# A change to a kernel

A Trainium2 kernel in Tile for eight cores. Each change is traced through the code before it is run; then its result is given, and at the end why.

## The inputs

From the reference program:

~~~python
D_MODEL = 1024
BATCH = 1
SEQ = 512
DEPTH = 2
CHUNK = 64
SC_WIDTH = D_MODEL // 2
SC_KERNEL = 3
GLA_HEADS = 4
GLA_DK = D_MODEL // 2 // GLA_HEADS
GLA_DV = D_MODEL // GLA_HEADS
GLA_RANK = 16
GLA_GATE_NORM = 16.0
CF_KERNEL = 31
MLP_HIDDEN = 4 * D_MODEL
EPS = 1e-6
GLA_KEY = GLA_HEADS * GLA_DK
GLA_VAL = GLA_HEADS * GLA_DV
AB_SPLIT = (SC_WIDTH, SC_WIDTH, SC_WIDTH, GLA_KEY, GLA_KEY, GLA_VAL, GLA_VAL, GLA_RANK)
AB_IN = sum(AB_SPLIT)
AB_MIX = SC_WIDTH + GLA_VAL
kernel_name = "hybrid_shortconv_gla_conformer_trunk"
_drawn_inputs = setup_float32
def setup_float32(seed: int = 0) -> dict:
    key = jax.random.key(0)
    ks = iter(jax.random.split(key, 32))
    ne = (DEPTH + 1) // 2
    no = DEPTH // 2
    D = D_MODEL
    def nrm(shape, scale):
        return jax.random.normal(next(ks), shape, jnp.float32) * scale
    def gain(shape):
        return 1.0 + nrm(shape, 0.02)
    return {
        "x": nrm((BATCH, SEQ, D), 1.0),
        "norm_mix_pre": gain((DEPTH, D)),
        "norm_mix_post": gain((DEPTH, D)),
        "norm_mlp_pre": gain((DEPTH, D)),
        "norm_mlp_post": gain((DEPTH, D)),
        "ab_w_in": nrm((ne, D, AB_IN), D ** -0.5),
        "gla_w_gk2": nrm((ne, GLA_RANK, GLA_KEY), GLA_RANK ** -0.5),
        "gla_b_gk2": nrm((ne, GLA_KEY), 0.01),
        "sc_w_conv": nrm((ne, SC_KERNEL, SC_WIDTH), SC_KERNEL ** -0.5),
        "gla_norm_g": gain((ne, GLA_DV)),
        "ab_w_out": nrm((ne, AB_MIX, D), AB_MIX ** -0.5),
        "cf_w_pw1": nrm((no, D, 2 * D), D ** -0.5),
        "cf_b_pw1": nrm((no, 2 * D), 0.01),
        "cf_w_dw": nrm((no, CF_KERNEL, D), CF_KERNEL ** -0.5),
        "cf_b_dw": nrm((no, D), 0.01),
        "cf_ln_g": gain((no, D)),
        "cf_ln_b": nrm((no, D), 0.01),
        "cf_w_pw2": nrm((no, D, D), D ** -0.5),
        "cf_b_pw2": nrm((no, D), 0.01),
        "mlp_w1": nrm((DEPTH, D, MLP_HIDDEN), D ** -0.5),
        "mlp_w2": nrm((DEPTH, MLP_HIDDEN, D), MLP_HIDDEN ** -0.5),
    }
def setup_float32(seed=0):
    import zlib
    import numpy as np
    out = dict(_drawn_inputs(seed))
    spreads = {}
    factors = {'norm_mix_post': 2.914,
     'norm_mlp_pre': 3.347,
     'norm_mlp_post': 10.866,
     'gla_b_gk2': 8.0,
     'gla_norm_g': 5.177,
     'cf_b_pw1': 8.0,
     'cf_b_dw': 5.486,
     'cf_ln_g': 24.762,
     'cf_ln_b': 49.831,
     'cf_b_pw2': 35.471}
    for name, (base, spread) in spreads.items():
        noise = np.random.default_rng([zlib.crc32(name.encode()), seed]).standard_normal(out[name].shape)
        drawn = base * np.exp(spread * noise) if base else spread * noise
        out[name] = __import__('jax').numpy.asarray(drawn.astype(out[name].dtype))
    for name, factor in factors.items():
        out[name] = (out[name] * factor).astype(out[name].dtype)
    return out
def setup_inputs():
    return {k: jnp.asarray(v).astype(jnp.bfloat16) for k, v in setup_float32(0).items()}
~~~

## The kernel

This version passes the check below. Lines that stand in the diff are not repeated here, as marked.

~~~python
import numpy as np
import concourse.tile as tile
import concourse.bass as bass
from concourse import mybir
BF = mybir.dt.bfloat16
F32 = mybir.dt.float32
A = mybir.ActivationFunctionType
Op = mybir.AluOpType
ALL = [list(range(8))]
EPS = 1e-6
def input_shard_spec():
    m = ("core_a", "core_b", "hbm")
    return {
        "mlp_w1": (None, None, m),
        "mlp_w2": (None, m, None),
        "cf_w_dw": (None, None, m),
        "cf_b_dw": (None, m),
    }
def kernel(tc, ins, outs):
    nc = tc.nc
    V, S, P, T = nc.vector, nc.scalar, nc.gpsimd, nc.tensor
    out = outs[0]
# ... lines 23 to 38 stand in the diff
    tri_d = nc.inline_tensor(tri_np)
    import contextlib
    with contextlib.ExitStack() as st:
        sb = st.enter_context(tc.sbuf_pool(name="sb", bufs=1))
# ... lines 43 to 138 stand in the diff
        hn = tl("hn", [128, 2, 1024])
        hh = tl("hh", [2, 1024])
        hT = tl("hT", [128, 8, 258])
        for q in range(2):
            S.activation(junk[:], xt[:, q], A.Square, accum_out=ssq[:, q:q + 1])
            S.activation(rs[:, q:q + 1], ssq[:, q:q + 1], A.Ln, scale=1.0 / 1024, bias=eps[:])
            S.activation(rs[:, q:q + 1], rs[:, q:q + 1], A.Exp, scale=-0.5)
            V.tensor_scalar(out=hn[:, q], in0=xt[:, q], scalar1=rs[:, q:q + 1], scalar2=None, op0=Op.mult)
# ... lines 147 to 153 stand in the diff
        V.tensor_scalar(out=hh[:], in0=xh[:], scalar1=rs[0:2, 2:3], scalar2=flags[0:2, 0:1], op0=Op.mult, op1=Op.mult)
# ... lines 155 to 161 stand in the diff
            o = ps[0:n, 0:cols]
            for k in range(8):
                T.matmul(o, lhsT=w[:, k, c0:c0 + n], rhs=(hr if rhs is None else rhs)[:, k], start=(k == 0), stop=(k == 7))
            return o
        lr_ps = proj(w_lr, 0, 16)
        lrT = tl("lrT", [16, 256])
        S.copy(lrT[:], lr_ps)
# ... lines 169 to 175 stand in the diff
        S.activation(t1[:], t1[:], A.Ln, bias=1.0)
        V.scalar_tensor_tensor(out=xg[:], in0=xg[:], scalar=0.0, in1=t1[:], op0=Op.min, op1=Op.subtract)
        Bc = tl("Bc", [128, 256], F32)
        V.tensor_tensor_scan(out=Bc[:], data0=cmask[:], data1=xg[:], initial=0.0, op0=Op.mult, op1=Op.add)
        Bv = Bc[:].rearrange("p (c s i) -> p c s i", c=4, s=4)
        Bs = Bc[:].rearrange("p (m i) -> p m i", i=16)
        ref = tl("ref", [128, 16], F32)
        V.tensor_copy(ref[:], Bs[:, :, 7])
        D = tl("D", [128, 256], F32)
        V.tensor_tensor(out=D[:].rearrange("p (m i) -> p m i", i=16), in0=Bs, in1=ref[:].unsqueeze(2).broadcast_to([128, 16, 16]), op=Op.subtract)
        Eq = tl("Eq", [128, 256], F32)
        S.activation(Eq[:], D[:], A.Exp, scale=1.0 / 16)
        Ek = tl("Ek", [128, 256], F32)
        S.activation(Ek[:], D[:], A.Exp, scale=-1.0 / 16)
        refc = ref[:].rearrange("p (c s) -> p c s", c=4)
        blast = Bv[:, :, 3, 15]
        er = tl("er", [128, 16], F32)
        S.activation(er[:], ref[:], A.Exp, scale=1.0 / 16)
        el = tl("el", [128, 16], F32)
        V.tensor_tensor(out=el[:].rearrange("p (c s) -> p c s", c=4), in0=blast.unsqueeze(2).broadcast_to([128, 4, 4]), in1=refc, op=Op.subtract)
        S.activation(el[:], el[:], A.Exp, scale=1.0 / 16)
        ec = tl("ec", [128, 4], F32)
        S.activation(ec[:], blast, A.Exp, scale=1.0 / 16)
        pre = tl("pre", [128, 4], F32)
        V.memset(pre[:, 0:1], 1.0)
        for c in range(1, 4):
            V.tensor_tensor(out=pre[:, c:c + 1], in0=pre[:, c - 1:c], in1=ec[:, c - 1:c], op=Op.mult)
        dfac = tl("dfac", [128, 4, 4, 4], F32)
        for s in range(4):
            V.tensor_tensor(out=dfac[:, :, s, 0:s + 1], in0=refc[:, :, s:s + 1].broadcast_to([128, 4, s + 1]), in1=refc[:, :, 0:s + 1], op=Op.subtract)
            S.activation(dfac[:, :, s, 0:s + 1], dfac[:, :, s, 0:s + 1], A.Exp, scale=1.0 / 16)
# ... lines 207 to 228 stand in the diff
        kdp = px.tile([128, 2, 128], BF, name="sm")
        for tb in range(2):
            T.transpose(kdp[:, tb], kd[:, tb * 128:(tb + 1) * 128], ident[:])
        kdT = tl("kdT", [128, 2, 128])
        V.tensor_copy(kdT[:], kdp[:])
        Sf = tl("Sf", [128, 4, 256], F32)
        Sb = tl("Sb", [128, 4, 256])
        for c in range(4):
            u_ps = mm_bank()
            pb = (c % 2) * 64
            T.matmul(u_ps[:, 0:256], lhsT=kdT[pb:pb + 64, c // 2], rhs=vsb[pb:pb + 64, c // 2], start=True, stop=True)
            if c == 0:
                V.tensor_copy(Sf[:, 0], u_ps[:, 0:256])
            else:
                V.scalar_tensor_tensor(out=Sf[:, c], in0=Sf[:, c - 1], scalar=ec[:, c:c + 1], in1=u_ps[:, 0:256], op0=Op.mult, op1=Op.add)
            S.copy(Sb[:, c], Sf[:, c])
        Srx = tl("Srx", [128, 8, 256])
# ... lines 246 to 251 stand in the diff
            for s in range(4):
                T.matmul(at_ps[pb:pb + 64, c // 2, s * 16:(s + 1) * 16], lhsT=KK[:, s, c], rhs=qq[:, c * 64 + s * 16:c * 64 + (s + 1) * 16], start=True, stop=True)
        for h in range(2):
            hp = slice(h * 64, h * 64 + 64)
            V.tensor_tensor(out=at[hp, :, hp], in0=at_ps[hp], in1=tri[hp].unsqueeze(1).broadcast_to([64, 2, 64]), op=Op.mult)
        sx = proj(w_sx, rhs=hT, cols=258)
        sxs = tl("sxs", [128, 258], F32)
        S.copy(sxs[:], sx)
        sc = proj(w_sc, rhs=hT, cols=258)
# ... lines 261 to 272 stand in the diff
            g_ps = proj(w_g, b * 128)
            gb = sg[:, b]
            V.tensor_scalar(out=gb, in0=g_ps, scalar1=-40.0, scalar2=None, op0=Op.max)
            S.activation(sgt[:, b], gb, A.Exp, scale=-1.0)
# ... lines 277 to 303 stand in the diff
        orr = tl("orr", [128, 256], F32)
# ... lines 305 to 456 stand in the diff
~~~

## The check

Each version is built for the chip and then run in the instruction-level simulator with its race detector on. The run must end, and the outputs must be finite and agree with the reference within bounds. A version can fail by a data race, a semaphore race, a deadlock, NaN or inf, wrong values, a read of memory that it has not written, or a refusal by the build. The simulator fills memory that was never written with NaN and refuses most reads of bytes that still belong to an earlier tile. Tile gives a tile its slot at its first write; tiles of one tag take their slots in the order in which the code first writes them, while other ready work may be reordered; a deadlock over slots is found when the kernel is built.

## Change 1, to the kernel above

~~~diff
--- before.py
+++ after.py
@@ -23,16 +23,13 @@
     pid = nc.sync.partition_id()
     half = pid // 4
     j = pid % 4
+    ahalf = nc.scalar.partition_id() // 4
     vpid = nc.vector.partition_id()
-    vhalf = vpid // 4
     vj = vpid % 4
     flags_np = np.zeros((8, 128, 2), np.float32)
     flags_np[4:, :, 0] = 1.0
     flags_d = nc.inline_tensor(flags_np)
     ident_d = nc.inline_tensor(np.eye(128, dtype=np.float32))
-    cmask_np = np.ones((128, 256), np.float32)
-    cmask_np[:, ::64] = 0.0
-    cmask_d = nc.inline_tensor(cmask_np)
     tri_np = np.zeros((128, 64), np.float32)
     for p in range(128):
         tri_np[p, (p % 64):] = 1.0
@@ -43,96 +40,119 @@
         pm = st.enter_context(tc.psum_pool(name="pm", bufs=4))
         px = st.enter_context(tc.psum_pool(name="px", bufs=2))
         py = st.enter_context(tc.psum_pool(name="py", bufs=1))
-        alias = {"hf1": "hf", "hf2": "hf", "hf3": "hf", "oall": "w_p2", "diag": "w_o", "hn": "u", "xt": "rsrc00", "Sf": "rdst00",
-                 "rsrc10": "rsrc00", "rsrc11": "rsrc01", "rdst10": "rdst00", "rdst11": "rdst01"}
+        alias = {"hf0_1": "hf0_0", "hf0_2": "hf0_0", "hf1_1": "hf1_0", "hf1_2": "hf1_0", "oall0": "w_p2", "hn": "u", "xt": "rsrc0", "Sf": "rdst0"}
         def tl(name, shape, dt=BF):
             return sb.tile(shape, dt, name=alias.get(name, name))
         def mm_bank(name="mm"):
             return pm.tile([128, 512], F32, name="mm")
         S.preload_act_table_set("natural_log_exp_and_others")
+        L = nc.sync
+        G = nc.gpsimd
         xt = tl("xt", [128, 2, 1024])
-        for q in range(2):
-            nc.sync.dma_start(out=xt[:, q], in_=ins["x"][0, bass.ds(half * 256 + q * 128, 128), :])
+        L.dma_start(out=xt[:, 0], in_=ins["x"][0, bass.ds(half * 256, 128), :])
+        S.dma_start(out=xt[:, 1], in_=ins["x"][0, bass.ds(ahalf * 256 + 128, 128), :])
+        identf = tl("identf", [128, 128], F32)
+        G.dma_start(out=identf[:], in_=ident_d[:])
+        vrA = tl("vrA", [16, 128])
+        G.memset(vrA[:], 0.0)
+        G.dma_start(out=vrA[0:8, :], in_=ins["norm_mix_pre"][0:1, :].rearrange("l (c p) -> (l c) p", p=128))
         xh = tl("xh", [2, 1024])
-        nc.sync.dma_start(out=xh[:], in_=ins["x"][0, 254:256, :])
-        identf = tl("identf", [128, 128], F32)
-        S.dma_start(out=identf[:], in_=ident_d[:])
-        flags = tl("flags", [128, 2], F32)
-        vr = tl("vr", [128, 128])
-        for n, (nm, r0) in enumerate((("norm_mix_pre", 0), ("norm_mix_post", 16), ("norm_mlp_pre", 32), ("norm_mlp_post", 48))):
-            S.dma_start(out=vr[r0:r0 + 16, :], in_=ins[nm][:, :].rearrange("l (c p) -> (l c) p", p=128))
-        for nm, r0, r in (("cf_ln_g", 64, 8), ("cf_ln_b", 72, 8), ("cf_b_pw2", 80, 8), ("gla_norm_g", 88, 2)):
-            S.dma_start(out=vr[r0:r0 + r, :], in_=ins[nm][:, :].rearrange("l (c p) -> (l c) p", p=128))
+        L.dma_start(out=xh[:], in_=ins["x"][0, 254:256, :])
         w_in = ins["ab_w_in"][0]
         def wcols(name, off, n, mul):
             t = tl(name, [128, 8, n])
-            nc.sync.dma_start(out=t[:], in_=w_in[:, bass.ds(j * mul + off, n)].rearrange("(k p) c -> p k c", p=128))
+            L.dma_start(out=t[:], in_=w_in[:, bass.ds(j * mul + off, n)].rearrange("(k p) c -> p k c", p=128))
             return t
+        w_lr = tl("w_lr", [128, 8, 16])
+        L.dma_start(out=w_lr[:], in_=w_in[:, 4608:4624].rearrange("(k p) c -> p k c", p=128))
+        wgk2 = tl("wgk2", [16, 128])
+        L.dma_start(out=wgk2[:], in_=ins["gla_w_gk2"][0, :, bass.ds(j * 128, 128)])
+        L.dma_start(out=vrA[8:9, :], in_=ins["gla_b_gk2"][0:1, bass.ds(j * 128, 128)])
         w_k = wcols("w_k", 2048, 128, 128)
-        w_lr = tl("w_lr", [128, 8, 16])
-        nc.sync.dma_start(out=w_lr[:], in_=w_in[:, 4608:4624].rearrange("(k p) c -> p k c", p=128))
-        wgk2 = tl("wgk2", [16, 128])
-        nc.sync.dma_start(out=wgk2[:], in_=ins["gla_w_gk2"][0, :, bass.ds(j * 128, 128)])
-        nc.sync.dma_start(out=vr[90:91, :], in_=ins["gla_b_gk2"][0:1, bass.ds(j * 128, 128)])
-        nc.sync.dma_start(out=vr[91:94, :], in_=ins["sc_w_conv"][0, :, bass.ds(j * 128, 128)])
-        nc.sync.dma_start(out=vr[94:95, :], in_=ins["cf_b_pw1"][0:1, bass.ds(pid * 128, 128)])
-        nc.sync.dma_start(out=vr[95:96, :], in_=ins["cf_b_pw1"][0:1, bass.ds(pid * 128 + 1024, 128)])
-        S.dma_start(out=vr[96:97, :], in_=ins["cf_b_dw"][:, :])
-        S.dma_start(out=vr[97:128, :], in_=ins["cf_w_dw"][0])
-        nc.sync.dma_start(out=flags[:], in_=flags_d[bass.ds(pid, 1)].rearrange("a p f -> (a p) f"))
+        w_v = wcols("w_v", 2560, 256, 256)
         w_q = wcols("w_q", 1536, 128, 128)
-        w_v = wcols("w_v", 2560, 256, 256)
+        vr = tl("vr", [128, 128])
+        flags = tl("flags", [128, 2], F32)
+        L.dma_start(out=flags[:], in_=flags_d[bass.ds(pid, 1)].rearrange("a p f -> (a p) f"))
         w_g = wcols("w_g", 3584, 256, 256)
         w_sx = wcols("w_sx", 0, 128, 128)
         w_sc = wcols("w_sc", 1024, 128, 128)
         w_sb = wcols("w_sb", 512, 128, 128)
-        cmask = tl("cmask", [128, 256], F32)
-        S.dma_start(out=cmask[:], in_=cmask_d[:])
+        L.dma_start(out=vr[91:94, :], in_=ins["sc_w_conv"][0, :, bass.ds(j * 128, 128)])
+        L.dma_start(out=vr[94:95, :], in_=ins["cf_b_pw1"][0:1, bass.ds(pid * 128, 128)])
+        L.dma_start(out=vr[95:96, :], in_=ins["cf_b_pw1"][0:1, bass.ds(pid * 128 + 1024, 128)])
         tri = tl("tri", [128, 64], F32)
-        S.dma_start(out=tri[:], in_=tri_d[:])
+        G.dma_start(out=tri[:], in_=tri_d[:])
+        for nm, r0 in (("norm_mix_pre", 0), ("norm_mix_post", 16), ("norm_mlp_pre", 32), ("norm_mlp_post", 48)):
+            G.dma_start(out=vr[r0:r0 + 16, :], in_=ins[nm][:, :].rearrange("l (c p) -> (l c) p", p=128))
+        for nm, r0, r in (("cf_ln_g", 64, 8), ("cf_ln_b", 72, 8), ("cf_b_pw2", 80, 8), ("gla_norm_g", 88, 2), ("gla_b_gk2", 90, 1)):
+            src = ins[nm][:, 0:128 * r]
+            G.dma_start(out=vr[r0:r0 + r, :], in_=src.rearrange("l (c p) -> (l c) p", p=128))
+        G.dma_start(out=vr[96:97, :], in_=ins["cf_b_dw"][:, :])
+        G.dma_start(out=vr[97:128, :], in_=ins["cf_w_dw"][0])
+        bp2 = tl("bp2", [1, 1024])
+        G.dma_start(out=bp2[:], in_=ins["cf_b_pw2"][:, :])
+        w_o = tl("w_o", [128, 3, 1024])
+        L.dma_start(out=w_o[:, 0], in_=ins["ab_w_out"][0, bass.ds(j * 128, 128), :])
+        L.dma_start(out=w_o[:, 1:3], in_=ins["ab_w_out"][0, bass.ds(j * 256 + 512, 256), :].rearrange("(k p) c -> p k c", p=128))
         xr = tl("xr", [64, 1024])
-        nc.sync.dma_start(out=xr[:], in_=ins["x"][0, bass.ds(pid * 64, 64), :])
-        w_o = tl("w_o", [128, 12, 1024])
-        for k in range(0, 12, 2):
-            nc.sync.dma_start(out=w_o[:, k:k + 2], in_=ins["ab_w_out"][0, k * 128:(k + 2) * 128].rearrange("(k p) c -> p k c", p=128))
-        w1, w2 = [], []
-        def load_mlp(l):
-            a = tl(f"w1_{l}", [128, 8, 512])
-            b = tl(f"w2_{l}", [128, 4, 1024])
+        for h in range(2):
+            L.dma_start(out=xr[h * 32:h * 32 + 32], in_=ins["x"][0, bass.ds(pid * 32 + h * 256, 32), :])
+        def gate(t, src):
+            if src is not None:
+                V.tensor_copy(t, src)
+        w1 = [tl(f"w1_{l}", [128, 8, 512]) for l in range(2)]
+        w2 = [tl(f"w2_{l}", [128, 4, 1024]) for l in range(2)]
+        w_p1 = tl("w_p1", [128, 2, 8, 128])
+        w_p2 = tl("w_p2", [128, 8, 1024])
+        def load_w1(l, src=None):
             for k in range(0, 8, 4):
-                nc.sync.dma_start(out=a[:, k:k + 4], in_=ins["mlp_w1"][l, k * 128:(k + 4) * 128].rearrange("(k p) c -> p k c", p=128))
+                gate(w1[l][0:1, k, 0:1], src)
+                L.dma_start(out=w1[l][:, k:k + 4], in_=ins["mlp_w1"][l, k * 128:(k + 4) * 128].rearrange("(k p) c -> p k c", p=128))
+        def load_w2(l, src=None):
             for k in range(0, 4, 2):
-                nc.sync.dma_start(out=b[:, k:k + 2], in_=ins["mlp_w2"][l, k * 128:(k + 2) * 128].rearrange("(k p) c -> p k c", p=128))
-            w1.append(a)
-            w2.append(b)
-        load_mlp(0)
-        w_p1 = tl("w_p1", [128, 2, 8, 128])
-        for h in range(2):
-            nc.sync.dma_start(out=w_p1[:, h], in_=ins["cf_w_pw1"][0, :, bass.ds(pid * 128 + h * 1024, 128)].rearrange("(k p) c -> p k c", p=128))
-        w_p2 = tl("w_p2", [128, 8, 1024])
-        for k in range(0, 8, 2):
-            nc.sync.dma_start(out=w_p2[:, k:k + 2], in_=ins["cf_w_pw2"][0, k * 128:(k + 2) * 128].rearrange("(k p) c -> p k c", p=128))
-        load_mlp(1)
+                gate(w2[l][0:1, k, 0:1], src)
+                L.dma_start(out=w2[l][:, k:k + 2], in_=ins["mlp_w2"][l, k * 128:(k + 2) * 128].rearrange("(k p) c -> p k c", p=128))
+        def load_p1(src):
+            for h in range(2):
+                gate(w_p1[0:1, h, 0, 0:1], src)
+                L.dma_start(out=w_p1[:, h], in_=ins["cf_w_pw1"][0, :, bass.ds(pid * 128 + h * 1024, 128)].rearrange("(k p) c -> p k c", p=128))
+        def load_p2(src):
+            for k in range(0, 8, 2):
+                gate(w_p2[0:1, k, 0:1], src)
+                L.dma_start(out=w_p2[:, k:k + 2], in_=ins["cf_w_pw2"][0, k * 128:(k + 2) * 128].rearrange("(k p) c -> p k c", p=128))
+        load_w1(0)
         ident = tl("ident", [128, 128])
         V.tensor_copy(ident[:], identf[:])
         onesd = tl("onesd", [128, 128])
         V.memset(onesd[:], 1.0 / 1024)
         ones256 = tl("ones256", [128, 128])
         V.memset(ones256[:], 1.0 / 256)
+        ones1 = tl("ones1", [1, 64])
+        V.memset(ones1[:], 1.0)
+        eps = tl("eps", [128, 1], F32)
+        V.memset(eps[:], EPS)
+        cmask = tl("cmask", [128, 256], F32)
+        V.memset(cmask[:], 1.0)
+        V.memset(cmask[:].rearrange("p (c i) -> p c i", i=64)[:, :, 0:1], 0.0)
         KK = tl("KK", [128, 4, 4, 64])
-        P.memset(KK[:], 0.0)
+        V.memset(KK[:], 0.0)
         at = tl("at", [128, 2, 128])
-        P.memset(at[:], 0.0)
+        V.memset(at[:], 0.0)
         up = tl("up", [128, 30 + 512])
-        P.memset(up[:, 0:30], 0.0)
+        V.memset(up[:, 0:30], 0.0)
+        vpa = px.tile([128, 16], BF, name="sm")
+        T.transpose(vpa[:], vrA[:], ident[0:16, 0:16])
+        veca = tl("veca", [128, 16], F32)
+        V.tensor_copy(veca[:], vpa[:])
         vps = px.tile([128, 128], BF, name="sm")
         T.transpose(vps[:], vr[:], ident[:])
         vec = tl("vec", [128, 128], F32)
         V.tensor_copy(vec[:], vps[:])
         def bc(col, n=8, w=64):
             return vec[:, col:col + n].unsqueeze(2).broadcast_to([128, n, w])
-        eps = tl("eps", [128, 1], F32)
-        V.memset(eps[:], EPS)
+        def bca(w):
+            return veca[:, 0:8].unsqueeze(2).broadcast_to([128, 8, w])
         junk = tl("junk", [128, 1024])
         ssq = tl("ssq", [128, 3], F32)
         rs = tl("rs", [128, 3], F32)
@@ -147,7 +167,7 @@
             tp = px.tile([128, 8, 128], BF, name="sm")
             for k in range(8):
                 T.transpose(tp[:, k], hn[:, q, k * 128:(k + 1) * 128], ident[:])
-            V.tensor_tensor(out=hT[:, :, 2 + q * 128:2 + (q + 1) * 128], in0=tp[:], in1=bc(0, 8, 128), op=Op.mult)
+            V.tensor_tensor(out=hT[:, :, 2 + q * 128:2 + (q + 1) * 128], in0=tp[:], in1=bca(128), op=Op.mult)
         S.activation(junk[0:2], xh[:], A.Square, accum_out=ssq[0:2, 2:3])
         S.activation(rs[0:2, 2:3], ssq[0:2, 2:3], A.Ln, scale=1.0 / 1024, bias=eps[0:2])
         S.activation(rs[0:2, 2:3], rs[0:2, 2:3], A.Exp, scale=-0.5)
@@ -155,7 +175,7 @@
         tph = px.tile([128, 8, 2], BF, name="sm")
         for k in range(8):
             T.transpose(tph[:, k], hh[:, k * 128:(k + 1) * 128], ident[0:2, 0:2])
-        V.tensor_tensor(out=hT[:, :, 0:2], in0=tph[:], in1=bc(0, 8, 2), op=Op.mult)
+        V.tensor_tensor(out=hT[:, :, 0:2], in0=tph[:], in1=bca(2), op=Op.mult)
         hr = hT[:, :, 2:258]
         def proj(w, c0=0, n=128, rhs=None, cols=256):
             ps = mm_bank()
@@ -169,7 +189,7 @@
         gk_ps = mm_bank()
         T.matmul(gk_ps[:, 0:256], lhsT=wgk2[:], rhs=lrT[:], start=True, stop=True)
         xg = tl("xg", [128, 256], F32)
-        V.tensor_scalar(out=xg[:], in0=gk_ps[:, 0:256], scalar1=vec[:, 90:91], scalar2=-160.0, op0=Op.add, op1=Op.max)
+        V.tensor_scalar(out=xg[:], in0=gk_ps[:, 0:256], scalar1=veca[:, 8:9], scalar2=-160.0, op0=Op.add, op1=Op.max)
         t1 = tl("t1", [128, 256], F32)
         S.activation(t1[:], xg[:], A.Abs)
         S.activation(t1[:], t1[:], A.Exp, scale=-1.0)
@@ -207,22 +227,12 @@
         k_ps = proj(w_k)
         kk = tl("kk", [128, 256])
         V.tensor_tensor(out=kk[:], in0=k_ps, in1=Ek[:], op=Op.mult)
-        q_ps = proj(w_q)
-        qq = tl("qq", [128, 256])
-        V.scalar_tensor_tensor(out=qq[:], in0=q_ps, scalar=float(128 ** -0.5), in1=Eq[:], op0=Op.mult, op1=Op.mult)
         vsb = tl("vsb", [128, 2, 256])
         for tb in range(2):
             v_ps = mm_bank()
             for k in range(8):
                 T.matmul(v_ps[:, 0:256], lhsT=hr[:, k, tb * 128:(tb + 1) * 128], rhs=w_v[:, k], start=(k == 0), stop=(k == 7))
             S.copy(vsb[:, tb], v_ps[:, 0:256])
-        kk4 = kk[:].rearrange("p (c s i) -> p c s i", c=4, s=4)
-        for s in range(4):
-            V.tensor_tensor(out=KK[:, s, :, 0:16 * (s + 1)].rearrange("p c (s i) -> p c s i", i=16), in0=kk4[:, :, 0:s + 1],
-                            in1=dfac[:, :, s, 0:s + 1].unsqueeze(3).broadcast_to([128, 4, s + 1, 16]), op=Op.mult)
-        qb = tl("qb", [128, 256])
-        V.tensor_tensor(out=qb[:].rearrange("p (m i) -> p m i", i=16), in0=qq[:].rearrange("p (m i) -> p m i", i=16),
-                        in1=er[:].unsqueeze(2).broadcast_to([128, 16, 16]), op=Op.mult)
         kd = tl("kd", [128, 256])
         V.tensor_tensor(out=kd[:].rearrange("p (m i) -> p m i", i=16), in0=kk[:].rearrange("p (m i) -> p m i", i=16),
                         in1=el[:].unsqueeze(2).broadcast_to([128, 16, 16]), op=Op.mult)
@@ -246,6 +256,16 @@
         with tc.collective(replica_groups=ALL, shared_outs=[Srx[:]], sems=1) as cc:
             inc = cc.remote_dma_broadcast_einops(Srx[:], Sb[:, 3], remote_sem=cc.sems[0], repeat="R p f -> S p R f")
             cc.wait_inc(cc.sems[0], inc, acquire=[Srx[:]])
+        q_ps = proj(w_q)
+        qq = tl("qq", [128, 256])
+        V.scalar_tensor_tensor(out=qq[:], in0=q_ps, scalar=float(128 ** -0.5), in1=Eq[:], op0=Op.mult, op1=Op.mult)
+        kk4 = kk[:].rearrange("p (c s i) -> p c s i", c=4, s=4)
+        for s in range(4):
+            V.tensor_tensor(out=KK[:, s, :, 0:16 * (s + 1)].rearrange("p c (s i) -> p c s i", i=16), in0=kk4[:, :, 0:s + 1],
+                            in1=dfac[:, :, s, 0:s + 1].unsqueeze(3).broadcast_to([128, 4, s + 1, 16]), op=Op.mult)
+        qb = tl("qb", [128, 256])
+        V.tensor_tensor(out=qb[:].rearrange("p (m i) -> p m i", i=16), in0=qq[:].rearrange("p (m i) -> p m i", i=16),
+                        in1=er[:].unsqueeze(2).broadcast_to([128, 16, 16]), op=Op.mult)
         at_ps = px.tile([128, 2, 64], F32, name="sm")
         for c in range(4):
             pb = (c % 2) * 64
@@ -261,12 +281,12 @@
         cx = tl("cx", [128, 258], F32)
         V.tensor_tensor(out=cx[:], in0=sc, in1=sxs[:], op=Op.mult)
         sbp = proj(w_sb)
-        ys = tl("ys", [128, 8, 3, 64])
+        ys = tl("ys", [128, 3, 256])
         ya = tl("ya", [128, 256], F32)
         V.tensor_scalar(out=ya[:], in0=cx[:, 0:256], scalar1=vec[:, 91:92], scalar2=None, op0=Op.mult)
         V.scalar_tensor_tensor(out=ya[:], in0=cx[:, 1:257], scalar=vec[:, 92:93], in1=ya[:], op0=Op.mult, op1=Op.add)
         V.scalar_tensor_tensor(out=ya[:], in0=cx[:, 2:258], scalar=vec[:, 93:94], in1=ya[:], op0=Op.mult, op1=Op.add)
-        V.tensor_tensor(out=ys[:, 0:4, 0], in0=ya[:].rearrange("p (s t) -> p s t", s=4), in1=sbp.rearrange("p (s t) -> p s t", s=4), op=Op.mult)
+        V.tensor_tensor(out=ys[:, 0], in0=ya[:], in1=sbp, op=Op.mult)
         sg = tl("sg", [128, 2, 256], F32)
         sgt = tl("sgt", [128, 2, 256], F32)
         for b in range(2):
@@ -277,27 +297,24 @@
             S.activation(sgt[:, b], sgt[:, b], A.Ln, bias=1.0)
             S.activation(sgt[:, b], sgt[:, b], A.Exp, scale=-1.0)
             V.scalar_tensor_tensor(out=gb, in0=gb, scalar=vec[:, 88 + b:89 + b], in1=sgt[:, b], op0=Op.mult, op1=Op.mult)
-        of = tl("of", [128, 2, 256], F32)
-        for b in range(2):
-            o_ps = mm_bank()
-            for tb in range(2):
-                T.matmul(o_ps[:, tb * 128:(tb + 1) * 128], lhsT=vsb[:, tb, b * 128:(b + 1) * 128], rhs=at[:, tb], start=True, stop=False, skip_group_check=True)
-                for c in (2 * tb, 2 * tb + 1):
-                    if c:
-                        T.matmul(o_ps[:, c * 64:(c + 1) * 64], lhsT=Sb[:, c - 1, b * 128:(b + 1) * 128], rhs=qb[:, c * 64:(c + 1) * 64], start=False, stop=True, skip_group_check=True)
-            S.copy(of[:, b], o_ps[:, 0:256])
         qx = tl("qx", [128, 256])
         V.tensor_tensor(out=qx[:].rearrange("p (c i) -> p c i", c=4), in0=qb[:].rearrange("p (c i) -> p c i", c=4),
                         in1=pre[:].unsqueeze(2).broadcast_to([128, 4, 64]), op=Op.mult)
         Sin = tl("Sin", [128, 256])
         V.tensor_scalar(out=Sin[:], in0=Srx[:, bass.ds(vj, 1), :].rearrange("p a f -> p (a f)"), scalar1=flags[:, 0:1], scalar2=None, op0=Op.mult)
-        o2 = mm_bank()
+        o_ps = py.tile([128, 2, 256], F32, name="acc0")
         for b in range(2):
-            T.matmul(o2[:, b * 256:(b + 1) * 256], lhsT=Sin[:, b * 128:(b + 1) * 128], rhs=qx[:], start=True, stop=True)
-        V.tensor_tensor(out=of[:], in0=of[:], in1=o2[:].rearrange("p (b t) -> p b t", b=2), op=Op.add)
+            for tb in range(2):
+                T.matmul(o_ps[:, b, tb * 128:(tb + 1) * 128], lhsT=vsb[:, tb, b * 128:(b + 1) * 128], rhs=at[:, tb], start=True, stop=False, skip_group_check=True)
+                for c in (2 * tb, 2 * tb + 1):
+                    if c:
+                        T.matmul(o_ps[:, b, c * 64:(c + 1) * 64], lhsT=Sb[:, c - 1, b * 128:(b + 1) * 128], rhs=qb[:, c * 64:(c + 1) * 64], start=False, stop=False, skip_group_check=True)
+        for b in range(2):
+            T.matmul(o_ps[:, b], lhsT=Sin[:, b * 128:(b + 1) * 128], rhs=qx[:], start=False, stop=True, skip_group_check=True)
         osq = tl("osq", [128, 2, 256])
-        S.activation(osq[:], of[:], A.Square)
-        V.tensor_tensor(out=of[:], in0=of[:], in1=sg[:], op=Op.mult)
+        S.activation(osq[:], o_ps[:], A.Square)
+        of = tl("of", [128, 2, 256], F32)
+        V.tensor_tensor(out=of[:], in0=o_ps[:], in1=sg[:], op=Op.mult)
         oms = px.tile([128, 256], F32, name="sm")
         for b in range(2):
             T.matmul(oms[:], lhsT=ones256[:], rhs=osq[:, b], start=(b == 0), stop=(b == 1))
@@ -305,152 +322,226 @@
         S.activation(orr[:], oms[:], A.Ln, bias=eps[:])
         S.activation(orr[:], orr[:], A.Exp, scale=-0.5)
         for b in range(2):
-            V.tensor_tensor(out=ys[:, 0:4, 1 + b], in0=of[:, b].rearrange("p (s t) -> p s t", s=4), in1=orr[:].rearrange("p (s t) -> p s t", s=4), op=Op.mult)
-        V.tensor_copy(ys[:, 4:8], ys[:, 0:4])
-        yr = tl("yr", [128, 8, 3, 64])
-        with tc.collective(replica_groups=ALL, shared_outs=[yr[:]], sems=1) as cc:
-            inc = cc.remote_dma_broadcast_einops(yr[:], ys[:], remote_sem=cc.sems[0], rearrange="R p S b t -> S p R b t")
-            cc.wait_inc(cc.sems[0], inc, acquire=[yr[:]])
-        yl = tl("yl", [128, 4, 3, 64])
-        V.tensor_copy(yl[:], yr[:, bass.ds(vhalf * 4, 4)])
+            V.tensor_tensor(out=ys[:, 1 + b], in0=of[:, b], in1=orr[:], op=Op.mult)
+        load_w2(0, Srx[0:1, 0, 0:1])
+        xres = tl("xres", [128, 8, 64], F32)
+        xb = tl("xb", [128, 8, 64])
+        xg2 = tl("xg2", [128, 8, 64], F32)
+        sq = tl("sq", [128, 8, 64])
+        sqx = tl("sqx", [128, 8, 64])
+        sx2 = tl("sx2", [128, 64], F32)
+        st2 = tl("st2", [128, 8, 2, 64])
+        yg = tl("yg", [128, 8, 64])
+        ygg = tl("ygg", [128, 8, 64], F32)
+        ta = tl("ta", [128, 8, 64], F32)
+        tb_ = tl("tb_", [128, 8, 64], F32)
+        r1 = tl("r1", [128, 64], F32)
+        r2 = tl("r2", [128, 64], F32)
+        rr = tl("rr", [128, 64], F32)
+        HV = (slice(0, 4), slice(4, 8))
+        def bk(r, n=4):
+            return r[:].unsqueeze(1).broadcast_to([128, n, 64])
+        def warm(n, rhs):
+            d = mm_bank()
+            for _ in range(n):
+                T.matmul(d[:], lhsT=onesd[:], rhs=rhs, start=True, stop=True)
+        def prep(gcol):
+            S.activation(sqx[:], xres[:], A.Square)
+            ps = px.tile([128, 64], F32, name="sm")
+            for k in range(8):
+                T.matmul(ps[:], lhsT=onesd[:], rhs=sqx[:, k], start=(k == 0), stop=(k == 7))
+            S.copy(sx2[:], ps[:])
+            S.copy(xb[:], xres[:])
+            if gcol is not None:
+                P.tensor_tensor(out=xg2[:], in0=xres[:], in1=bc(gcol), op=Op.mult)
+        def norms(ys2, gpost, gpre):
+            ps = px.tile([128, 3, 64], F32, name="sm")
+            for h in range(2):
+                hs_ = HV[h]
+                S.activation(sq[:, hs_], ys2[h], A.Square)
+                V.tensor_tensor(out=yg[:, hs_], in0=ys2[h], in1=bc(gpost + 4 * h, 4), op=Op.mult)
+                if gpre is not None:
+                    V.tensor_tensor(out=st2[:, hs_, 0], in0=xb[:, hs_], in1=yg[:, hs_], op=Op.mult)
+                    S.activation(st2[:, hs_, 1], yg[:, hs_], A.Square)
+            for k in range(8):
+                T.matmul(ps[:, 0], lhsT=onesd[:], rhs=sq[:, k], start=(k == 0), stop=(k == 7), skip_group_check=True)
+            if gpre is not None:
+                for k in range(8):
+                    T.matmul(ps[:, 1:3], lhsT=onesd[:], rhs=st2[:, k], start=(k == 0), stop=(k == 7), skip_group_check=True)
+            S.activation(r1[:], ps[:, 0], A.Ln, bias=eps[:])
+            S.activation(r1[:], r1[:], A.Exp, scale=-0.5)
+            if gpre is None:
+                return
+            warm(8, sq[:].rearrange("p k t -> p (k t)"))
+            V.tensor_tensor(out=ygg[:], in0=yg[:], in1=bc(gpre), op=Op.mult)
+            V.tensor_tensor(out=rr[:], in0=ps[:, 2], in1=r1[:], op=Op.mult)
+            V.scalar_tensor_tensor(out=rr[:], in0=ps[:, 1], scalar=2.0, in1=rr[:], op0=Op.mult, op1=Op.add)
+            V.tensor_tensor(out=rr[:], in0=rr[:], in1=r1[:], op=Op.mult)
+            V.tensor_tensor(out=rr[:], in0=rr[:], in1=sx2[:], op=Op.add)
+            S.activation(r2[:], rr[:], A.Ln, bias=eps[:])
+            S.activation(r2[:], r2[:], A.Exp, scale=-0.5)
+            V.tensor_tensor(out=rr[:], in0=r1[:], in1=r2[:], op=Op.mult)
+        nag = [0]
+        def fused(ys2, gpost, gpre, gnext):
+            n = nag[0]
+            nag[0] += 1
+            hs = [tl(f"hs{n}_{h}", [128, 4, 64]) for h in range(2)]
+            hf = [tl(f"hf{h}_{n}", [128, 8, 4, 64]) for h in range(2)]
+            with tc.collective(replica_groups=ALL, shared_outs=[hf[0][:], hf[1][:]], sems=2) as cc:
+                norms(ys2, gpost, gpre)
+                for h in range(2):
+                    V.tensor_tensor(out=ta[:, HV[h]], in0=xg2[:, HV[h]], in1=bk(r2), op=Op.mult)
+                    V.tensor_tensor(out=tb_[:, HV[h]], in0=ygg[:, HV[h]], in1=bk(rr), op=Op.mult)
+                    V.tensor_tensor(out=hs[h][:], in0=ta[:, HV[h]], in1=tb_[:, HV[h]], op=Op.add)
+                    inc = cc.remote_dma_broadcast_einops(hf[h][:], hs[h][:], remote_sem=cc.sems[h], repeat="R p k t -> S p R k t")
+                for h in range(2):
+                    cc.wait_inc(cc.sems[h], inc, acquire=[hf[h][:]])
+            V.tensor_tensor(out=tb_[:], in0=yg[:], in1=bk(r1, 8), op=Op.mult)
+            V.tensor_tensor(out=xres[:], in0=xres[:], in1=tb_[:], op=Op.add)
+            prep(gnext)
+            return hf
+        PIECES = ((0, 4), (4, 6), (6, 8))
+        def reduce_scatter(make, l):
+            accs = [py.tile([128, 4, 64], F32, name=f"acc{h}") for h in range(2)]
+            src = [tl(f"rsrc{i}", [128, 8, b - a, 64]) for i, (a, b) in enumerate(PIECES)]
+            dst = [tl(f"rdst{i}", [128, 8, b - a, 64]) for i, (a, b) in enumerate(PIECES)]
+            with tc.collective(replica_groups=ALL, shared_outs=[d[:] for d in dst], sems=len(PIECES)) as cc:
+                incs = []
+                for i, (a, b) in enumerate(PIECES):
+                    for cb in range(a, b):
+                        ps = mm_bank()
+                        make(cb, ps)
+                        o, pv = src[i][:, :, cb - a], ps[:].rearrange("p (s t) -> p s t", s=8)
+                        if cb % 2:
+                            S.copy(o, pv)
+                        else:
+                            V.tensor_copy(o, pv)
+                    incs.append(cc.remote_dma_broadcast_einops(dst[i][:], src[i][:], remote_sem=cc.sems[i], rearrange="R p S c t -> S p R c t"))
+                for i, (a, b) in enumerate(PIECES):
+                    cc.wait_inc(cc.sems[i], incs[i], acquire=[dst[i][:]])
+                    for r in range(8):
+                        T.matmul(accs[a // 4][:, a % 4:a % 4 + b - a], lhsT=ident[:], rhs=dst[i][:, r], start=(r == 0), stop=(r == 7), skip_group_check=True)
+            return [x[:] for x in accs], dst[-1]
+        def mlp(l, hf):
+            u = sb.tile([128, 4, 512], BF, name="u")
+            banks = [mm_bank() for _ in range(4)]
+            for h in range(2):
+                for hb in range(4):
+                    for k in range(4):
+                        T.matmul(banks[hb][:], lhsT=w1[l][:, 4 * h + k, hb * 128:(hb + 1) * 128], rhs=hf[h][:, :, k, :], start=(h == 0 and k == 0), stop=(h == 1 and k == 3))
+            for hb in range(4):
+                ur = sb.tile([128, 512], F32, name="ur", bufs=2)
+                if hb % 2:
+                    S.activation(ur[:], banks[hb][:], A.Relu)
+                    S.activation(u[:, hb], ur[:], A.Square)
+                else:
+                    V.tensor_scalar(out=ur[:], in0=banks[hb][:], scalar1=0.0, scalar2=None, op0=Op.max)
+                    V.tensor_tensor(out=u[:, hb], in0=ur[:], in1=banks[hb][:], op=Op.mult)
+            def make(cb, ps):
+                for hb in range(4):
+                    T.matmul(ps[:], lhsT=w2[l][:, hb, cb * 128:(cb + 1) * 128], rhs=u[:, hb], start=(hb == 0), stop=(hb == 3))
+            return reduce_scatter(make, l)
         xrp = px.tile([128, 8, 64], BF, name="sm")
         for k in range(8):
             T.transpose(xrp[:, k], xr[:, k * 128:(k + 1) * 128], ident[0:64, 0:64])
-        xres = tl("xres", [128, 8, 64], F32)
         V.tensor_copy(xres[:], xrp[:])
-        def stats(src, ones, n=8):
-            ps = px.tile([128, 64], F32, name="sm")
-            for k in range(n):
-                T.matmul(ps[:], lhsT=ones[:], rhs=src[:, k], start=(k == 0), stop=(k == n - 1))
-            return ps
-        def rstd(ps):
-            r = sb.tile([128, 64], F32, name="rstd", bufs=2)
-            S.activation(r[:], ps[:], A.Ln, bias=eps[:])
-            S.activation(r[:], r[:], A.Exp, scale=-0.5)
-            return r[:].unsqueeze(1).broadcast_to([128, 8, 64])
-        sq = tl("sq", [128, 8, 64])
-        yg = tl("yg", [128, 8, 64], F32)
-        def post_norm(y, gcol):
-            if isinstance(y, list):
-                for i, yy in enumerate(y):
-                    S.activation(sq[:, 4 * i:4 * i + 4], yy, A.Square)
-                    V.tensor_tensor(out=yg[:, 4 * i:4 * i + 4], in0=yy, in1=bc(gcol + 4 * i, 4), op=Op.mult)
-            else:
-                S.activation(sq[:], y, A.Square)
-                V.tensor_tensor(out=yg[:], in0=y, in1=bc(gcol), op=Op.mult)
-            r = rstd(stats(sq, onesd))
-            V.tensor_tensor(out=yg[:], in0=yg[:], in1=r, op=Op.mult)
-            V.tensor_tensor(out=xres[:], in0=xres[:], in1=yg[:], op=Op.add)
-        nag = [0]
-        def pre_norm_gather(gcol):
-            nag[0] += 1
-            hs = tl(f"hs{nag[0]}", [128, 8, 64])
-            S.activation(sq[:], xres[:], A.Square)
-            V.tensor_tensor(out=yg[:], in0=xres[:], in1=bc(gcol), op=Op.mult)
-            r = rstd(stats(sq, onesd))
-            V.tensor_tensor(out=hs[:], in0=yg[:], in1=r, op=Op.mult)
-            hf = tl(f"hf{nag[0]}", [128, 8, 8, 64])
-            with tc.collective(replica_groups=ALL, shared_outs=[hf[:]], sems=1) as cc:
-                inc = cc.remote_dma_broadcast_einops(hf[:], hs[:], remote_sem=cc.sems[0], repeat="R p k t -> S p R k t")
-                cc.wait_inc(cc.sems[0], inc, acquire=[hf[:]])
-            return hf
-        def mlp(l, hf):
-            u = sb.tile([128, 4, 512], BF, name="u")
-            for hb in range(4):
-                ps = mm_bank()
-                for k in range(8):
-                    T.matmul(ps[:], lhsT=w1[l][:, k, hb * 128:(hb + 1) * 128], rhs=hf[:, :, k, :], start=(k == 0), stop=(k == 7))
-                ur = sb.tile([128, 512], F32, name="ur", bufs=2)
-                V.tensor_scalar(out=ur[:], in0=ps[:], scalar1=0.0, scalar2=None, op0=Op.max)
-                S.activation(u[:, hb], ur[:], A.Square)
-            ysum = []
-            for pc in range(2):
-                rsrc = tl(f"rsrc{l}{pc}", [128, 8, 4, 64])
-                for c in range(4):
+        prep(32)
+        accs = [py.tile([128, 4, 2, 32], F32, name=f"acc{h}") for h in range(2)]
+        osrc = [tl(f"osrc{i}", [128, 8, 4, 32]) for i in range(2)]
+        odst = [tl(f"odst{i}", [128, 8, 4, 32]) for i in range(2)]
+        with tc.collective(replica_groups=ALL, shared_outs=[d[:] for d in odst], sems=2) as cc:
+            for i in range(2):
+                for c2 in range(2):
                     ps = mm_bank()
-                    cb = pc * 4 + c
-                    for hb in range(4):
-                        T.matmul(ps[:], lhsT=w2[l][:, hb, cb * 128:(cb + 1) * 128], rhs=u[:, hb], start=(hb == 0), stop=(hb == 3))
-                    if c % 2:
-                        S.copy(rsrc[:, :, c], ps[:].rearrange("p (s t) -> p s t", s=8))
-                    else:
-                        V.tensor_copy(rsrc[:, :, c], ps[:].rearrange("p (s t) -> p s t", s=8))
-                rdst = tl(f"rdst{l}{pc}", [128, 8, 4, 64])
-                with tc.collective(replica_groups=ALL, shared_outs=[rdst[:]], sems=1) as cc:
-                    inc = cc.remote_dma_broadcast_einops(rdst[:], rsrc[:], remote_sem=cc.sems[0], rearrange="R p S c t -> S p R c t")
-                    cc.wait_inc(cc.sems[0], inc, acquire=[rdst[:]])
-                acc = py.tile([128, 4, 64], F32, name=f"acc{pc}")
-                for r in range(8):
-                    T.matmul(acc[:], lhsT=ident[:], rhs=rdst[:, r], start=(r == 0), stop=(r == 7))
-                ysum.append(acc[:])
-            return ysum
-        y_ps = mm_bank()
-        yv = y_ps[:].rearrange("p (c t) -> p c t", c=8)
-        for c in range(8):
-            n = 0
-            for jj in range(4):
-                for b in range(3):
-                    kb = jj if b == 0 else 4 + 2 * jj + b - 1
-                    T.matmul(yv[:, c], lhsT=w_o[:, kb, c * 128:(c + 1) * 128], rhs=yl[:, jj, b], start=(n == 0), stop=(n == 11))
-                    n += 1
-        post_norm(yv, 16)
-        hf = pre_norm_gather(32)
-        ysum = mlp(0, hf)
-        post_norm(ysum, 48)
-        hf = pre_norm_gather(8)
+                    for c in range(2):
+                        cb = 4 * i + 2 * c2 + c
+                        for b in range(3):
+                            T.matmul(ps[:, c * 256:(c + 1) * 256], lhsT=w_o[:, b, cb * 128:(cb + 1) * 128], rhs=ys[:, b], start=(b == 0), stop=(b == 2))
+                    pv = ps[:].rearrange("p (c s t) -> p c s t", c=2, s=8)
+                    ov = osrc[i][:, :, 2 * c2:2 * c2 + 2].rearrange("p s c t -> p c s t")
+                    for c in range(2):
+                        if c:
+                            S.copy(ov[:, c], pv[:, c])
+                        else:
+                            V.tensor_copy(ov[:, c], pv[:, c])
+                inc = cc.remote_dma_broadcast_einops(odst[i][:], osrc[i][:], remote_sem=cc.sems[i], rearrange="R p S c t -> S p R c t")
+            for i in range(2):
+                cc.wait_inc(cc.sems[i], inc, acquire=[odst[i][:]])
+                for h in range(2):
+                    for r in range(4):
+                        T.matmul(accs[i][:, :, h], lhsT=ident[:], rhs=odst[i][:, 4 * h + r], start=(r == 0), stop=(r == 3), skip_group_check=True)
+        hf = fused([x[:].rearrange("p c h t -> p c (h t)") for x in accs], 16, 32, 8)
+        load_p1(hf[0][0:1, 0, 0, 0:1])
+        load_p2(hf[0][0:1, 0, 0, 0:1])
         diag = tl("diag", [128, 31, 128])
-        for k in range(31):
-            P.tensor_scalar(out=diag[:, k], in0=ident[:], scalar1=vec[:, 97 + k:98 + k], scalar2=None, op0=Op.mult)
-        ups = []
-        for h in (1, 0):
-            ps = mm_bank()
-            for k in range(8):
-                T.matmul(ps[:], lhsT=w_p1[:, h, k], rhs=hf[:, :, k, :], start=(k == 0), stop=(k == 7))
-            ups.append(ps)
-        sig = tl("sig", [128, 512], F32)
-        S.activation(sig[:], ups[0][:], A.Sigmoid, bias=vec[:, 95:96])
-        V.scalar_tensor_tensor(out=up[:, 30:542], in0=ups[1][:], scalar=vec[:, 94:95], in1=sig[:], op0=Op.add, op1=Op.mult)
-        cps = mm_bank()
-        for k in range(31):
-            T.matmul(cps[:], lhsT=diag[:, k], rhs=up[:, k:k + 512], start=(k == 0), stop=(k == 30))
-        dsrc = tl("dsrc", [128, 8, 64])
-        V.tensor_scalar(out=dsrc[:], in0=cps[:].rearrange("p (s t) -> p s t", s=8), scalar1=vec[:, 96:97], scalar2=None, op0=Op.add)
-        S.preload_act_table_set("natural_log_exp_and_others")
+        V.tensor_tensor(out=diag[:], in0=ident[:].unsqueeze(1).broadcast_to([128, 31, 128]), in1=vec[:, 97:128].unsqueeze(2).broadcast_to([128, 31, 128]), op=Op.mult)
+        ysum, last = mlp(0, hf)
+        load_w1(1, last[0:1, 0, 0, 0:1])
+        hf = fused(ysum, 48, 8, 40)
+        ups = [mm_bank(), mm_bank()]
+        for h in range(2):
+            for q in (1, 0):
+                for k in range(4):
+                    T.matmul(ups[q][:], lhsT=w_p1[:, q, 4 * h + k], rhs=hf[h][:, :, k, :], start=(h == 0 and k == 0), stop=(h == 1 and k == 3))
+        sig = tl("sig", [128, 2, 8, 32], F32)
+        def tv(ps, h):
+            return ps[:].rearrange("p (r h t) -> p h r t", r=8, h=2)[:, h]
+        cps = [mm_bank(), mm_bank()]
+        dsrc = tl("dsrc", [128, 8, 2, 32])
         ddst = tl("ddst", [128, 8, 64])
         with tc.collective(replica_groups=ALL, shared_outs=[ddst[:]], sems=1) as cc:
-            inc = cc.remote_dma_broadcast_einops(ddst[:], dsrc[:], remote_sem=cc.sems[0], rearrange="R p S t -> S p R t")
+            for h in range(2):
+                S.activation(sig[:, h], tv(ups[1], h), A.Sigmoid, bias=vec[:, 95:96])
+                V.scalar_tensor_tensor(out=up[:, 30 + 256 * h:286 + 256 * h].rearrange("p (r t) -> p r t", t=32), in0=tv(ups[0], h), scalar=vec[:, 94:95], in1=sig[:, h], op0=Op.add, op1=Op.mult)
+            tc.keep_in_program_order(S.preload_act_table_set("natural_log_exp_and_others"))
+            for h in range(2):
+                for k in range(31):
+                    T.matmul(cps[h][:, 0:256], lhsT=diag[:, k], rhs=up[:, 256 * h + k:256 * h + k + 256], start=(k == 0), stop=(k == 30))
+                V.tensor_scalar(out=dsrc[:, :, h], in0=cps[h][:, 0:256].rearrange("p (s t) -> p s t", s=8), scalar1=vec[:, 96:97], scalar2=None, op0=Op.add)
+            inc = cc.remote_dma_broadcast_einops(ddst[:], dsrc[:].rearrange("p s h t -> p s (h t)"), remote_sem=cc.sems[0], rearrange="R p S t -> S p R t")
             cc.wait_inc(cc.sems[0], inc, acquire=[ddst[:]])
-        mu = stats(ddst, onesd)
+        load_w2(1, ddst[0:1, 0, 0:1])
+        mu = px.tile([128, 64], F32, name="sm")
+        for k in range(8):
+            T.matmul(mu[:], lhsT=onesd[:], rhs=ddst[:, k], start=(k == 0), stop=(k == 7))
         xc = tl("xc", [128, 8, 64], F32)
         V.tensor_tensor(out=xc[:], in0=ddst[:], in1=mu[:].unsqueeze(1).broadcast_to([128, 8, 64]), op=Op.subtract)
         S.activation(sq[:], xc[:], A.Square)
         V.tensor_tensor(out=xc[:], in0=xc[:], in1=bc(64), op=Op.mult)
-        r = rstd(stats(sq, onesd))
-        V.tensor_tensor(out=xc[:], in0=xc[:], in1=r, op=Op.mult)
-        V.tensor_tensor(out=xc[:], in0=xc[:], in1=bc(72), op=Op.add)
+        vps_ = px.tile([128, 64], F32, name="sm")
+        for k in range(8):
+            T.matmul(vps_[:], lhsT=onesd[:], rhs=sq[:, k], start=(k == 0), stop=(k == 7))
+        S.activation(r1[:], vps_[:], A.Ln, bias=eps[:])
+        S.activation(r1[:], r1[:], A.Exp, scale=-0.5)
+        accs = [py.tile([128, 4, 64], F32, name=f"acc{h}") for h in range(2)]
+        for c in range(8):
+            T.matmul(accs[c // 4][:, c % 4], lhsT=bp2[:, c * 128:(c + 1) * 128], rhs=ones1[:], start=True, stop=False, skip_group_check=True)
         sl = tl("sl", [128, 8, 64])
-        S.activation(sl[:], xc[:], A.Silu)
-        S.preload_act_table_set("natural_log_exp_and_others")
-        y_ps = mm_bank()
-        yv = y_ps[:].rearrange("p (c t) -> p c t", c=8)
-        for c in range(8):
-            for k in range(8):
-                T.matmul(yv[:, c], lhsT=w_p2[:, k, c * 128:(c + 1) * 128], rhs=sl[:, k], start=(k == 0), stop=(k == 7))
-        ysb = tl("ysb", [128, 8, 64], F32)
-        V.tensor_tensor(out=ysb[:], in0=yv, in1=bc(80), op=Op.add)
-        post_norm(ysb[:], 24)
-        hf = pre_norm_gather(40)
-        ysum = mlp(1, hf)
-        post_norm(ysum, 56)
+        for h in range(2):
+            V.tensor_tensor(out=xc[:, HV[h]], in0=xc[:, HV[h]], in1=bk(r1), op=Op.mult)
+            V.tensor_tensor(out=xc[:, HV[h]], in0=xc[:, HV[h]], in1=bc(72 + 4 * h, 4), op=Op.add)
+            S.activation(sl[:, HV[h]], xc[:, HV[h]], A.Silu)
+            for c in range(8):
+                for k in range(4 * h, 4 * h + 4):
+                    T.matmul(accs[c // 4][:, c % 4], lhsT=w_p2[:, k, c * 128:(c + 1) * 128], rhs=sl[:, k], start=False, stop=(k == 7), skip_group_check=True)
+        tc.keep_in_program_order(S.preload_act_table_set("natural_log_exp_and_others"))
+        hf = fused([x[:] for x in accs], 24, 40, None)
+        ysum, _ = mlp(1, hf)
+        norms(ysum, 56, None)
         xo = tl("xo", [128, 8, 64])
-        V.tensor_copy(xo[:], xres[:])
-        ops = px.tile([64, 8, 128], BF, name="sm")
-        for k in range(8):
-            T.transpose(ops[:, k], xo[:, k], ident[:])
-        orow = tl("orow", [64, 1024])
-        V.tensor_copy(orow[:], ops[:].rearrange("p k c -> p (k c)"))
-        oall = tl("oall", [64, 8, 1024])
-        with tc.collective(replica_groups=ALL, shared_outs=[oall[:]], sems=1) as cc:
-            inc = cc.remote_dma_broadcast_einops(oall[:], orow[:], remote_sem=cc.sems[0], repeat="R p f -> S p R f")
-            cc.wait_inc(cc.sems[0], inc, acquire=[oall[:]])
-        nc.sync.dma_start(out=out[0].rearrange("(r p) c -> p r c", p=64), in_=oall[:])
+        oall = [tl(f"oall{h}", [64, 8, 512]) for h in range(2)]
+        orow = [tl(f"orow{h}", [64, 512]) for h in range(2)]
+        with tc.collective(replica_groups=ALL, shared_outs=[oall[0][:], oall[1][:]], sems=2) as cc:
+            for h in range(2):
+                V.tensor_tensor(out=tb_[:, HV[h]], in0=yg[:, HV[h]], in1=bk(r1), op=Op.mult)
+                V.tensor_tensor(out=xo[:, HV[h]], in0=xres[:, HV[h]], in1=tb_[:, HV[h]], op=Op.add)
+                ops = px.tile([64, 4, 128], BF, name="sm")
+                for k in range(4):
+                    T.transpose(ops[:, k], xo[:, 4 * h + k], ident[:])
+                V.tensor_copy(orow[h][:], ops[:].rearrange("p k c -> p (k c)"))
+                inc = cc.remote_dma_broadcast_einops(oall[h][:], orow[h][:], remote_sem=cc.sems[h], repeat="R p f -> S p R f")
+            for h in range(2):
+                cc.wait_inc(cc.sems[h], inc, acquire=[oall[h][:]])
+        for h in range(2):
+            for q in range(2):
+                (L if q else S).dma_start(out=out[0, q * 256:(q + 1) * 256, h * 512:(h + 1) * 512].rearrange("(r t) c -> t r c", t=32), in_=oall[h][q * 32:(q + 1) * 32])
~~~

### Trace

1. The hunks in order.
   - Hunk 1 drops `vhalf` and the `cmask_d` constant and adds `ahalf` on the ScalarE queue.
   - Hunk 2 rewrites aliases and loads: `vrA`/`veca` carry the early vectors, `bp2` and `ones1` are new, `w_o` shrinks to three row blocks, `xr` holds two 32-token pieces, and late weights load behind `gate` copies.
   - Hunks 3 to 5 move column 0:8 and 90 reads to `veca`.
   - Hunks 6 and 7 move q, `KK` and `qb` work below the `Srx` collective.
   - Hunk 8 makes `ys` `[128, 3, 256]`.
   - Hunk 9 replaces two `mm_bank` tiles plus `o2` by one `o_ps` in tag `acc0`.
   - Hunk 10 replaces the rest: `fused`, `reduce_scatter`, a scattered output projection, a split convolution, a bias matmul, and a two-part output.

2. Are `vrA` and `vr` fully written before their transposes? `vrA` is `[16, 128]`: `G.memset(vrA[:], 0.0)`, then rows 0:8 and row 8 by DMA; rows 9 to 15 stay zero. `vr`: 0:64 from four norms of 16 rows, 64:88 from three of 8, 88:90 `gla_norm_g`, row 90 `gla_b_gk2`, 91:94 `sc_w_conv`, 94, 95, 96, then 97:128. All 128 rows have a writer. The row-90 source is `ins[nm][:, 0:128 * r]` with r = 1, one row of 128, and nothing printed reads `vec` column 90 any more. `cmask` becomes ones with a zero at every 64th column, as `cmask_np[:, ::64] = 0.0` gave.

3. Slots. `hn` and `u` are both 4096 bytes per partition; `xt` and `rsrc0`, `Sf` and `rdst0` likewise. `oall0` takes 8 × 512 × 2 = 8192 bytes of the 16384 of `w_p2`, and is first written after the last `w_p2` matmul. `hf0_0`, `hf0_1`, `hf0_2` follow each other, each read before the next collective names it. The gated tiles are separate names. Does `w_p2` get its slot late enough? Its first write is the gate copy in `load_p2`, which precedes `oall0` in code; no inversion within a tag.

4. PSUM banks: `pm` 4, `px` 2, `py` `acc0` and `acc1`, so 8 in all. In `mlp` four `mm` banks are held together; the first `make` bank waits for `banks[0]`, whose readers are the `ur` and `u` instructions, and these wait on no later bank. `ups` and `cps` also make four. `warm` takes one bank that nobody reads. No cycle over slots shows.

5. Operands. `V.tensor_tensor(out=of[:], in0=o_ps[:], in1=sg[:], ...)` has one PSUM input; `u[:, hb]` from `ur` and a bank has one; `rr` from `ps[:, 2]` and `r1` has one. The only GpSimd arithmetic, on `xg2`, reads `xres` and `vec`, both SBUF. These are legal: the Trainium skill allows a VectorE instruction one PSUM tensor input and GpSimd none.

6. Now `o_ps`, `[128, 2, 256]` F32: 512 columns, 2048 bytes, exactly one bank, all four quadrants written by M = 128. The Trainium skill states, under its PSUM rules, that a matmul with `first_mm` clears the has_written bits of the whole 2 KiB bank in the quadrants it writes, leaving data alone, and that a later matmul without it overwrites where the bit is clear. Do the several `start=True` matmuls leave the right bits for the final ones? Run by hand, numbering columns 0:512 over (b, t):
   - b = 0, tb = 0: `start=True` on 0:128; set bits are 0:128. c = 0 is skipped by `if c:`; c = 1 adds at 64:128. Correct so far.
   - b = 0, tb = 1: `start=True` on 128:256 clears the bank; set bits are 128:256 only. c = 2 and c = 3 add at 128:192 and 192:256.
   - b = 1, tb = 0: `start=True` on 256:384; set bits are 256:384 only. c = 1 adds at 320:384.
   - b = 1, tb = 1: `start=True` on 384:512; set bits are 384:512 only. c = 2, 3 add there.
   - The last loop, `T.matmul(o_ps[:, b], lhsT=Sin[...], rhs=qx[:], start=False, stop=True, ...)`: b = 0 covers 0:256, all bits clear, so it overwrites the whole intra-half result. b = 1 covers 256:512: 256:384 is overwritten, 384:512 accumulates.

7. Could the order on TensorE rescue this? Matmuls start and complete in program order. All four `start=True` matmuls precede the `Sin` loop in code. Even another order of those four groups would leave only one 128-column block with its bits set, unless `Sin` matmuls ran between them. The removed code did not depend on this: each b had its own bank, each block was completed before the next start, and the carry-in went to `o2` and was added by VectorE. `skip_group_check=True` changes no flag; it also silences the group check here.

8. What is lost? On cores 0 to 3 `flags[:, 0:1]` is 0, so `Sin` is zero. There columns 0:384 become 0 instead of the attention output, and only 384:512 survive. `osq` is then mostly zero and `orr` comes out of `oms` plus `eps`. This is finite: Ln of at least 1e-6, then Exp of -0.5 times it. On cores 4 to 7 the same columns hold only the carried-in state. The product goes to `ys[:, 1 + b]`, two thirds of the mixing input, and then through `norm_mix_post`. No NaN follows, but the values are far off.

9. Is the same pattern elsewhere? `accs[c // 4][:, c % 4]` with `bp2`: c = 0, 1, 2, 3 each `start=True` in one bank. After c = 3 only columns 192:256 keep their bits, so the k = 0 matmul onto c = 0, 1, 2 overwrites the bias; c = 4, 5, 6 likewise. Only blocks 3 and 7 keep `cf_b_pw2`. This is a second fault of the same kind, smaller: bias near 0.35 beside a projection of inputs scaled by about 25.

10. The other shared banks. In `norms`, group `ps[:, 0]` ends at k = 7 before `ps[:, 1:3]` starts. In `reduce_scatter`, each piece runs r = 0 to 7 whole before the next piece starts. In the output projection each 256-column group is finished before the next, and `accs[i][:, :, h]` runs four whole matmuls. A cleared bit on a finished group harms nothing; these hold.

11. Token layout: core pid owns tokens `pid * 32 + h * 256`. `osrc` splits 256 local tokens into 8 × 32, and sources 0:4 give half 0, 4:8 half 1, matching `4 * h + r`. `tv` maps (r, h, t) into `up` at 30 + 256h + 32r + t, and the output DMA uses `q * 256` with `(r t)`. Consistent. Semaphore waits use per-piece `incs` where sizes differ and one `inc` where both halves are equal.

12. Weighing: no race, hang or refusal was found in the printed lines. The `o_ps` overwrite is certain on the written order and is met first, in the mixer; the lost bias follows later. The forecast is finite outputs that disagree widely with the reference.

Verdict before the run: it gives wrong values (chance of passing: 8 in 100).

### Result

The version was refused by the build.

~~~text
ValueError: Not enough space for pool "sb" with 213.71875 kb per partition, max_allocated=0 in MemoryType.SB. There was 207.8740234375 kb per partition left
Pool allocated at kernel.py:46
~~~

## Trying a fix

The message says pool `sb` needs 213.71875 kb per partition and 207.8740234375 kb was left, 5.84 kb short. Counting one slot per name, padded to 32 bytes, `ur` twice, gives 218848 bytes, exactly that figure. Change 1's second output tile tips it: `alias` covers `oall0`, but `oall1` `[64, 8, 512]` takes 8192 fresh bytes, beside `diag`'s 7936 and the new norm tiles. A repair must free 5985 bytes without overlapping live data. `w1_0` has exactly 8192 bytes and is last read in `mlp(0)`, so `oall1` fits there; `diag`'s slot would have to grow. Steps 6 and 9 already found the has_written faults in `o_ps` and `accs`; only each bank's first matmul may keep its start.

~~~diff
--- before.py
+++ after.py
@@ -41,5 +41,5 @@
         px = st.enter_context(tc.psum_pool(name="px", bufs=2))
         py = st.enter_context(tc.psum_pool(name="py", bufs=1))
-        alias = {"hf0_1": "hf0_0", "hf0_2": "hf0_0", "hf1_1": "hf1_0", "hf1_2": "hf1_0", "oall0": "w_p2", "hn": "u", "xt": "rsrc0", "Sf": "rdst0"}
+        alias = {"hf0_1": "hf0_0", "hf0_2": "hf0_0", "hf1_1": "hf1_0", "hf1_2": "hf1_0", "oall0": "w_p2", "oall1": "w1_0", "hn": "u", "xt": "rsrc0", "Sf": "rdst0"}
         def tl(name, shape, dt=BF):
             return sb.tile(shape, dt, name=alias.get(name, name))
@@ -306,5 +306,5 @@
         for b in range(2):
             for tb in range(2):
-                T.matmul(o_ps[:, b, tb * 128:(tb + 1) * 128], lhsT=vsb[:, tb, b * 128:(b + 1) * 128], rhs=at[:, tb], start=True, stop=False, skip_group_check=True)
+                T.matmul(o_ps[:, b, tb * 128:(tb + 1) * 128], lhsT=vsb[:, tb, b * 128:(b + 1) * 128], rhs=at[:, tb], start=(b == 0 and tb == 0), stop=False, skip_group_check=True)
                 for c in (2 * tb, 2 * tb + 1):
                     if c:
@@ -516,5 +516,5 @@
         accs = [py.tile([128, 4, 64], F32, name=f"acc{h}") for h in range(2)]
         for c in range(8):
-            T.matmul(accs[c // 4][:, c % 4], lhsT=bp2[:, c * 128:(c + 1) * 128], rhs=ones1[:], start=True, stop=False, skip_group_check=True)
+            T.matmul(accs[c // 4][:, c % 4], lhsT=bp2[:, c * 128:(c + 1) * 128], rhs=ones1[:], start=(c % 4 == 0), stop=False, skip_group_check=True)
         sl = tl("sl", [128, 8, 64])
         for h in range(2):
~~~

The alias takes the total to 210656 bytes, 205.71875 kb, about 2.16 kb under the limit. `w1_0` is written long before `oall1` and its last reads precede that collective, so no slot cycle appears. In each mended bank the first matmul clears all bits, and later blocks overwrite once, then accumulate. The risk is that queue order must keep that first matmul first, and that a fault which the refusal hid, such as a deadlock or race, now shows. Chance of passing: 76 in 100.

The patched version passed the check.

The pass confirms that the pool fits and that the three edits together give right values; no run separates them, and the patched version was not run on a chip. The patch cures the refusal and keeps the change. `oall1` now waits for `w1_0`'s last reads in `mlp(0)`. "only each bank's first matmul may keep its start" is right for `o_ps` and for the two banks of the `bp2` matmuls, but it is not a rule for every bank: in `norms`, `ps[:, 1:3]` restarts a bank safely after `ps[:, 0]` is finished.

## Why change 1 failed

The sum follows from the code and from Tile: tiles of one tag share its `bufs` slots of the largest size, and every other name adds its own. Before the change, the aliases put `diag` in `w_o` and the whole `oall` in `w_p2`.

For values, the Trainium skill's PSUM rule decides: a starting matmul clears the bits of its whole bank in the quadrants it writes, so a block that still has to accumulate must see no later start there. The old code added the carried-in state and `cf_b_pw2` on VectorE.

On a chip. The build refuses this version, so no program exists and nothing reaches a chip.

The trace in hindsight. Step 3, headed "Slots", went wrong. It compared a few pairs, noted that `oall0` takes 8192 of the 16384 bytes of `w_p2`, and never asked where `oall1` goes. The alias table of that version has no entry for `oall1`. No step formed the pool total, although every shape needed for it is printed. Step 12's "no race, hang or refusal was found" therefore rested on an addition not made. Its forecast of finite outputs, like the verdict of wrong values, is false for this version: the build comes before any value. Its "met first" holds only between the two value faults.

On the has_written bits, steps 6 to 9 hold by the PSUM rule. The patched version has neither value fault: it uses `start=(b == 0 and tb == 0)` for `o_ps` and `start=(c % 4 == 0)` for the `bp2` matmuls, one start per bank. No run shows the wrong values themselves, because the only version with those faults was refused. Step 9's surviving bias blocks, 3 and 7, are right by the rule.

To carry over. When a change adds a tag to an SBUF pool, enlarges the largest tile of a tag, raises `bufs` or takes an alias away, add up the padded bytes of all slots, `bufs` times the largest tile for each distinct tag, and compare the sum with the space left before tracing values.
